# A change to a kernel

A Trainium2 kernel in Tile. Each change is traced through the code before it is run; then its result is given, and at the end why.

## The inputs

From the reference program:

~~~python
D_MODEL = 2048
BATCH = 1
SEQ = 512
DEPTH = 1
DEC_BATCH = 8
DEC_SEQ = 4
PAST_LEN = 2048
PAGE_SIZE = 128
ATTN_WIDTH = D_MODEL // 2
HEAD_DIM = 64
N_HEADS = ATTN_WIDTH // HEAD_DIM
DILATED_PATTERNS = ((128, 1), (512, 4), (2048, 16))
MAX_WINDOW = max(w for w, _ in DILATED_PATTERNS)
POOL_WIDTH = D_MODEL - ATTN_WIDTH
POOL_WINDOWS = (2, 4, 8, 16)
N_POOL_GROUPS = len(POOL_WINDOWS)
POOL_GROUP_WIDTH = POOL_WIDTH // N_POOL_GROUPS
POOL_HIST = max(POOL_WINDOWS) - 1
MIX_WIDTH = ATTN_WIDTH + POOL_WIDTH
IN_WIDTH = 4 * ATTN_WIDTH + 2 * POOL_WIDTH
BLOCK = 128
EPS = 1e-6
ATTN_SCALE = HEAD_DIM ** -0.5
kernel_name = "hymba_dilated_window_pool_hybrid_step"
_drawn_inputs = setup_inputs
def setup_inputs(seed: int = 0) -> dict:
    key = jax.random.key(seed)
    ks = jax.random.split(key, 12)
    buf = min(MAX_WINDOW, PAST_LEN)
    f32 = jnp.float32
    x_prompt = jax.random.normal(ks[0], (BATCH, SEQ, D_MODEL), f32)
    x_sample = jax.random.normal(ks[1], (DEC_BATCH, DEC_SEQ, D_MODEL), f32)
    cache_k = jax.random.normal(ks[2], (DEPTH, DEC_BATCH, buf, N_HEADS, HEAD_DIM), f32)
    cache_v = jax.random.normal(ks[3], (DEPTH, DEC_BATCH, buf, N_HEADS, HEAD_DIM), f32)
    state_pool = jax.random.normal(ks[4], (DEPTH, DEC_BATCH, POOL_HIST, POOL_WIDTH), f32)
    norm_g = 1.0 + 0.02 * jax.random.normal(ks[5], (DEPTH, D_MODEL), f32)
    w_in = jax.random.normal(ks[6], (DEPTH, D_MODEL, IN_WIDTH), f32) * D_MODEL ** -0.5
    w_pool = jax.random.normal(ks[7], (DEPTH, N_POOL_GROUPS, POOL_GROUP_WIDTH, POOL_GROUP_WIDTH), f32) * POOL_GROUP_WIDTH ** -0.5
    pool_scale = 1.0 + 0.02 * jax.random.normal(ks[8], (DEPTH, POOL_WIDTH), f32)
    w_out = jax.random.normal(ks[9], (DEPTH, MIX_WIDTH, D_MODEL), f32) * MIX_WIDTH ** -0.5
    final_norm_g = 1.0 + 0.02 * jax.random.normal(ks[10], (D_MODEL,), f32)
    return {"x_prompt": x_prompt, "x_sample": x_sample, "cache_k": cache_k, "cache_v": cache_v,
            "state_pool": state_pool, "norm_g": norm_g, "w_in": w_in, "w_pool": w_pool,
            "pool_scale": pool_scale, "w_out": w_out, "final_norm_g": final_norm_g}
def setup_inputs(seed=0):
    import zlib
    import numpy as np
    out = dict(_drawn_inputs(seed))
    spreads = {}
    factors = {'norm_g': 2.737, 'pool_scale': 8.0, 'final_norm_g': 2.863}
    for name, (base, spread) in spreads.items():
        noise = np.random.default_rng([zlib.crc32(name.encode()), seed]).standard_normal(out[name].shape)
        drawn = base * np.exp(spread * noise) if base else spread * noise
        out[name] = __import__('jax').numpy.asarray(drawn.astype(out[name].dtype))
    for name, factor in factors.items():
        out[name] = (out[name] * factor).astype(out[name].dtype)
    return out
~~~

## The kernel

This version passes the check below. Lines that stand in the diff are not repeated here, as marked.

~~~python
from contextlib import ExitStack
import numpy as np
import concourse.bass as bass
import concourse.tile as tile
from concourse import mybir
from concourse._compat import with_exitstack
F32 = mybir.dt.float32
F32R = mybir.dt.float32r
AF = mybir.ActivationFunctionType
ALU = mybir.AluOpType
AX = mybir.AxisListType
PSUM = bass.MemoryType.PSUM
D = 2048
NP = 512
NB, NS = 8, 4
NT = NP + NB * NS
HALF = NT // 2
DT = D // 128
W = 1024
ROWS = 2048
EPS = 1e-6
# ... lines 22 to 27 stand in the diff
C_OH = 964
C_RC = 996
# ... lines 30 to 40 stand in the diff
    late = ExitStack()
    ctx.enter_context(late)
# ... lines 43 to 66 stand in the diff
    gcol = c[:, C_G:C_G + DT]
    order = []
    for p in range(8):
        order += [("q", p), ("k", p), ("v", p), ("g", p)]
    for g in range(4):
        order += [("u", 2 * g), ("u", 2 * g + 1), ("p", 2 * g), ("p", 2 * g + 1)]
    base = {"q": 0, "k": 8, "v": 16, "g": 24, "u": 32, "p": 40}
    gpe = 2048 // GS
    src = []
    for kind, i in order:
        src += [w_in[base[kind] + i, :, a * GS:(a + 1) * GS] for a in range(gpe)]
    n_in = len(src)
# ... lines 79 to 88 stand in the diff
            wL[n] = wp.tile([128, GS], F32R, name="wL", bufs=2)
            act.activation(wH[n], raw[n], AF.Copy)
            dve.tensor_tensor(wL[n], raw[n], wH[n].bitcast(F32), ALU.subtract)
    w_load(0)
    xH = [per.tile([128, NT], F32R, name=f"xH{d}") for d in range(DT)]
    xL = [per.tile([128, NT], F32R, name=f"xL{d}") for d in range(DT)]
    acc = at.tile([128, NT], F32, name="acc", tag="sil", bufs=2)
    rstd = per.tile([128, NT], F32, name="rstd")
    xr = {}
    def x_load(d):
        xr[d] = at.tile([128, NT], F32, name="xr", tag="PT", bufs=3)
        sp.dma_start(xr[d], xT[:, d, :])
    def x_split(d):
        act.activation(xH[d], xr[d], AF.Copy, scale=gcol[:, d:d + 1])
        dve.scalar_tensor_tensor(xL[d], xr[d], gcol[:, d:d + 1], xH[d].bitcast(F32), ALU.mult, ALU.subtract)
# ... lines 104 to 110 stand in the diff
    pool.memset(ones, 1.0)
    exph = per.tile([128, 1], F32, name="exph")
    pool.memset(exph, -0.5)
    zero = per.tile([128, 1], F32, name="zero")
    pool.memset(zero, 0.0)
    def pow_rstd(dst, s, n):
        pool.tensor_scalar(dst, s, 1.0 / D, EPS, op0=ALU.mult, op1=ALU.add)
        pool.tensor_tensor(dst, dst, exph[:n].to_broadcast(list(dst.shape)), ALU.pow)
    def rstd_rows():
        b = bank()
        for t in range(5):
            n = 128 if t < 4 else 32
            pe.matmul(b[:n, t:t + 1], acc[:, 128 * t:128 * t + n], ones, start=True, stop=True)
        r5 = per.tile([128, 5], F32, name="r5")
        dve.memset(r5, 1.0)
        dve.tensor_copy(r5[:, 0:4], b[:, 0:4])
        dve.tensor_copy(r5[:32, 4:5], b[:32, 4:5])
        pow_rstd(r5, r5, 128)
        b2 = bank()
        for t in range(4):
            pe.transpose(b2[:, 128 * t:128 * t + 128], r5[:, t:t + 1].to_broadcast([128, 128]), ident)
        dve.tensor_copy(rstd[:, 0:512], b2)
        b3 = bank()
# ... lines 134 to 140 stand in the diff
    PA = per.tile([128, 412], F32, name="PA")
    pool.memset(PA, 0.0)
    pr = {}
    qd = {}
    def quad(Q):
        if Q not in qd:
            r = sa.tile([64, 256], F32, name="kvnew", bufs=2)
            qd[Q] = dict(
                q=sa.tile([64, 256], F32R, name="qm", bufs=2),
                k=r[0:32],
                v=r[32:64],
                sil=sa.tile([128, 2, 32], F32, name="silS", bufs=2),
                ready=set(),
            )
        return qd[Q]
    def scaled(ps, neg=None, tag="zr", bufs=2):
        z = slot(tag, bufs)
        for h in range(2):
            s = slice(h * HALF, (h + 1) * HALF)
            if neg is None:
                dve.tensor_tensor(z[:, s], ps[h], rstd[:, s], ALU.mult)
            else:
                dve.scalar_tensor_tensor(z[:, s], ps[h], neg, rstd[:, s], ALU.mult, ALU.mult)
        return z
    def sample_rows(z):
        b = bank()
        pe.transpose(b[0:32, 0:128], z[:, NP:NT], ident)
# ... lines 168 to 192 stand in the diff
            o, n = 64 * s, 64 - 64 * s
# ... lines 194 to 252 stand in the diff
                S = bank()
# ... lines 254 to 306 stand in the diff
        else:
            sp.dma_start(t[0:96], cache[b, 1536:1920, cols].rearrange("(a r) e -> a r e", r=4))
            t2 = sa.tile([128, 256], F32, name="kvc", bufs=2)
            sp.dma_start(t2, cache[b, 1920:2048, cols])
            kvt[n] = (t, t2)
    def kv_store(n):
        Q, kv, b, h = halves[n]
        out = (ks, vs)[kv]
        cols = slice(256 * Q, 256 * Q + 256)
        t = kvt[n]
        if h == 0:
            sp.dma_start(out[b, 0:1520, cols].rearrange("(a r) e -> a r e", r=16)[:, 12:16, :], t[0][1:96])
# ... lines 319 to 432 stand in the diff
        hist[cb] = at.tile([128, NB, 15], F32, name="hist", bufs=2)
        sp.dma_start(hist[cb].rearrange("p b t -> p (b t)"), stT[:, 120 * cb:120 * cb + 120])
    def ev_u(cb, ps):
        g = cb // 2
        w = 2 << g
        U = slot("qS", 2)
# ... lines 439 to 464 stand in the diff
                                 US[:, :, 15:19], ALU.mult, ALU.subtract)
# ... lines 466 to 488 stand in the diff
            pH, pL = pg[g][k]
            ws = slice(256 * k + 128 * d, 256 * k + 128 * d + 128)
            for n, (a, b) in enumerate(((h, pH), (h, pL), (l, pH))):
# ... lines 492 to 504 stand in the diff
    evac = {"q": ev_q, "k": ev_k, "v": ev_v, "g": ev_g, "u": ev_u, "p": ev_p}
    bulk = []
    for b in range(NB):
        for a in range(6):
            for s_, d_ in ((ck, ks), (cv, vs)):
                lo = 256 * a
# ... lines 511 to 516 stand in the diff
                sp.dma_start(*bulk[bulk_n[0]])
                bulk_n[0] += 1
    mixH, mixL = {}, {}
    def mix_split(e, k):
        m = mixA[e] if e < 8 else mixP[e - 8]
        mixH[e] = per.tile([128, NT], F32R, name=f"xH{k}")
# ... lines 523 to 529 stand in the diff
    w_split(0)
    last = len(order) - 1
    spg = 16 // gpe
    for eb, (kind, i) in enumerate(order):
        ps = [pm.tile([128, 512], F32, name="mm")[:, :HALF] for _ in range(2)]
        for d in range(DT):
            n, r = divmod(eb * DT + d, spg)
            if eb == 0:
                if d + 2 < DT:
                    x_load(d + 2)
                x_split(d)
            if r == 0:
                w_load(n + 2)
                w_split(n + 1)
            ws = slice(128 * r, 128 * r + 128)
            for m, (a, b) in enumerate(((wH[n], xH[d]), (wH[n], xL[d]), (wL[n], xH[d]))):
                for h in range(2):
                    pe.matmul(ps[h], a[:, ws], b[:, h * HALF:(h + 1) * HALF], start=(d == 0 and m == 0),
                              stop=(d == DT - 1 and m == 2))
            if eb == 0 and d == DT - 1:
                kv_advance(0)
# ... lines 551 to 586 stand in the diff
                    pe.matmul(acc5[t], a[:, 128 * t:128 * t + 128], b[:, ws], start=(e == 0 and m == 0),
                              stop=(e == 15 and m == 2))
            if e % 4 == 3:
                for j in range(4):
                    n2, r2 = divmod(n_in * epg + cc * 16 + e - 3 + j, epg)
                    pe.matmul(acc5[4][32 * j:32 * j + 32], mixS[:, e - 3 + j],
                              raw[n2][:, 512 * r2:512 * r2 + 512], start=(e == 3), stop=(e == 15),
                              skip_group_check=True, tile_position=(0, 32 * j))
        for t in range(4):
            dve.tensor_tensor(xt[t][:, cols], acc5[t], xt[t][:, cols], ALU.add)
# ... lines 597 to 612 stand in the diff
    out = np.zeros((128, C_N), f)
    out[:, C_ID:C_ID + 128] = np.eye(128, dtype=f)
    def nbias(delta):
        n = (delta <= 128).astype(int) + ((delta % 4 == 0) & (delta <= 512)) + ((delta % 16 == 0) & (delta <= 2048))
        n = np.where(delta >= 0, n, 0)
        return np.where(n > 0, -np.log(np.maximum(n, 1)), MASKED).astype(f)
    p = np.arange(128)[:, None]
    out[:, C_NBP:C_NBP + NP] = nbias(384 + p - np.arange(NP)[None, :])
    i = (p // 4) % 4
    row = np.arange(96)[None, :]
    j = np.arange(4)[None, :]
    out[:, C_NBS:C_NBS + 96] = nbias(ROWS + i - (16 * row + i))
    out[:, C_NBS + 96:C_NBS + 192] = nbias(ROWS + i - (1536 + 4 * row + i))
    out[:, C_NBS + 192:C_NBS + 196] = nbias(i - j)
    out[:, C_NBS + 196:C_NBS + 324] = nbias(ROWS + i - (1920 + np.arange(128)[None, :]))
    out[:64, C_OH:C_OH + 32] = (np.arange(64)[:, None] % 32 == np.arange(32)[None, :])
    for g in range(4):
        out[:, C_RC + 16 * g:C_RC + 16 * g + 16] = 1.0 / np.arange(1, 17, dtype=f)
    return out
_OUTS = [("y", (NT, D)), ("kpT", (W, NP)), ("vpT", (W, NP)), ("ppT", (128, 120)), ("ks", (NB, ROWS, W)),
         ("vs", (NB, ROWS, W)), ("psT", (128, 960))]
def kernel(**inputs):
    import concourse.bacc as _bacc
    import concourse.tile as _tile
    from concourse import mybir as _mybir
    from concourse.bass_utils import run_bass_kernel_spmd as _run
    a = {k: np.asarray(v) for k, v in inputs.items()}
    x = np.concatenate([a["x_prompt"].reshape(NP, D), a["x_sample"].reshape(NB * NS, D)])
    cst = _constants()
    cst[:, C_G:C_G + DT] = a["norm_g"].reshape(DT, 128).T
    cst[:, C_PS:C_PS + 8] = a["pool_scale"].reshape(8, 128).T
    ins = {
        "xT": x.T.reshape(DT, 128, NT).transpose(1, 0, 2),
        "xtok": x,
        "ck": a["cache_k"].reshape(NB, ROWS, W),
        "cv": a["cache_v"].reshape(NB, ROWS, W),
        "stT": a["state_pool"].reshape(NB, 15, 8, 128).transpose(3, 2, 0, 1).reshape(128, 960),
        "w_in": a["w_in"].reshape(DT, 128, 48, 128).transpose(2, 1, 0, 3).reshape(48, 128, 2048),
        "w_pool": a["w_pool"].reshape(4, 2, 128, 256).transpose(2, 0, 1, 3).reshape(128, 2048),
        "w_out": a["w_out"].reshape(16, 128, 4, 512).transpose(2, 1, 0, 3).reshape(4, 128, 8192),
        "cst": cst,
        "fg": a["final_norm_g"].reshape(D),
    }
    nc = _bacc.Bacc("TRN2", target_bir_lowering=False, num_devices=1)
    arrays, args = {}, []
    for name, v in ins.items():
        v = np.ascontiguousarray(v)
        arrays[f"in_{name}_dram"] = v
        args.append(nc.dram_tensor(f"in_{name}_dram", v.shape, _mybir.dt.from_np(v.dtype), kind="ExternalInput").ap())
    for name, shape in _OUTS:
        args.append(nc.dram_tensor(f"out_{name}_dram", shape, _mybir.dt.float32, kind="ExternalOutput").ap())
    with _tile.TileContext(nc) as tc:
        kernel_body(tc, *args)
    r = _run(nc, [arrays], core_ids=[0])
    o = {name: r.results[0][f"out_{name}_dram"] for name, _ in _OUTS}
    return (
        o["y"][:NP].reshape(1, NP, D),
        o["y"][NP:].reshape(NB, NS, D),
        np.ascontiguousarray(o["kpT"].T).reshape(1, 1, NP, 16, 64),
        np.ascontiguousarray(o["vpT"].T).reshape(1, 1, NP, 16, 64),
        np.ascontiguousarray(o["ppT"].reshape(128, 8, 15).transpose(2, 1, 0)).reshape(1, 1, 15, W),
        o["ks"].reshape(1, NB, ROWS, 16, 64),
        o["vs"].reshape(1, NB, ROWS, 16, 64),
        np.ascontiguousarray(o["psT"].reshape(128, 8, NB, 15).transpose(2, 3, 1, 0)).reshape(1, NB, 15, W),
    )
~~~

## The check

Each version is built for the chip and then run in the instruction-level simulator with its race detector on. The run must end, and the outputs must be finite and agree with the reference within bounds. A version can fail by a data race, a semaphore race, a deadlock, NaN or inf, wrong values, a read of memory that it has not written, or a refusal by the build. The simulator fills memory that was never written with NaN and refuses most reads of bytes that still belong to an earlier tile. Tile gives a tile its slot at its first write; tiles of one tag take their slots in the order in which the code first writes them, while other ready work may be reordered; a deadlock over slots is found when the kernel is built.

## Change 1, to the kernel above

~~~diff
--- before.py
+++ after.py
@@ -22,6 +22,8 @@
 BIG = 3.0e38
 MASKED = 1.0e30
 GS = 1024
+KV_BUFS = 4
+KV_LAG = 5.0
 C_ID = 0
 C_NBP = 128
 C_NBS = 640
@@ -30,11 +32,43 @@
 C_G = 1060
 C_PS = 1076
 C_N = 1084
+class Paced:
+    def __init__(self, eng, now, cost):
+        self.eng, self.now, self.cost, self.t = eng, now, cost, 0.0
+    def __getattr__(self, name):
+        f = getattr(self.eng, name)
+        def call(*args, **kw):
+            self.t = max(self.t, self.now()) + self.cost(name, args, kw)
+            return f(*args, **kw)
+        return call
+def _free(ap):
+    n = 1
+    for d in ap.shape[1:]:
+        n *= d
+    return n
+def _pe_cost(name, args, kw):
+    n = _free(args[0])
+    if name == "transpose":
+        return 0.11
+    if args[1].dtype == F32R:
+        return max(n, 256) / 2400
+    t = 4 * max(n, 64) / 2400
+    return t / 4 if kw.get("tile_position") is not None else t / (2 if args[1].shape[-1] == 64 else 1)
+def _dve_cost(name, args, kw):
+    n = _free(args[1] if name == "tensor_reduce" else args[0])
+    fast = name in ("tensor_scalar", "tensor_copy") and args[1].space != PSUM
+    return 0.07 + n / (1920 if fast else 960)
+def _act_cost(name, args, kw):
+    return 0.06 if name == "dma_start" else 0.2 + _free(args[0]) / 1200
 @with_exitstack
 def kernel_body(ctx: ExitStack, tc: tile.TileContext, xT, xtok, ck, cv, stT, w_in, w_pool, w_out,
                            cst, fg, y, kpT, vpT, ppT, ks, vs, psT):
     nc = tc.nc
-    pe, act, dve, pool, sp = nc.tensor, nc.scalar, nc.vector, nc.gpsimd, nc.sync
+    sp = nc.sync
+    pe = Paced(nc.tensor, lambda: 0.0, _pe_cost)
+    act = Paced(nc.scalar, lambda: pe.t, _act_cost)
+    dve = Paced(nc.vector, lambda: pe.t, _dve_cost)
+    pool = Paced(nc.gpsimd, lambda: pe.t, lambda name, args, kw: 0.1 + _free(args[0]) / 430)
     ctx.enter_context(tc.manual_schedule())
     per = ctx.enter_context(tc.tile_pool(name="per", bufs=1))
     wp = ctx.enter_context(tc.tile_pool(name="wp", bufs=1))
@@ -43,24 +77,40 @@
     at = late.enter_context(tc.tile_pool(name="at", bufs=1))
     sa = late.enter_context(tc.tile_pool(name="sa", bufs=1))
     pm = late.enter_context(tc.tile_pool(name="pm", bufs=4, space=PSUM))
-    px = late.enter_context(tc.tile_pool(name="px", bufs=3, space=PSUM))
+    px = late.enter_context(tc.tile_pool(name="px", bufs=2, space=PSUM))
     po = late.enter_context(tc.tile_pool(name="po", bufs=1, space=PSUM))
     def bank(shape=(128, 512)):
-        return px.tile(list(shape), F32, name="aux", bufs=3)
+        return px.tile(list(shape), F32, name="aux", bufs=2)
     def slot(tag, bufs, dt=F32, cols=NT):
         return at.tile([128, cols], dt, name=tag, tag=tag, bufs=bufs)
-    tasks = []
-    clock = [0]
-    def spawn(gen, delay=0):
-        tasks.append([clock[0] + delay, gen])
+    tasks, fillers = [], []
+    def spawn(gen, delay=0.0):
+        tasks.append([pe.t + delay, gen])
+    def resume(t):
+        try:
+            w = next(t[1])
+        except StopIteration:
+            return False
+        t[0] = w if callable(w) else pe.t + (w or 0.0)
+        return True
+    def due(t):
+        return t[0]() if callable(t[0]) else t[0] <= pe.t
     def tick():
-        clock[0] += 1
         for t in list(tasks):
-            if t[0] <= clock[0]:
-                try:
-                    t[0] = clock[0] + (next(t[1]) or 1)
-                except StopIteration:
-                    tasks.remove(t)
+            if due(t) and not resume(t):
+                tasks.remove(t)
+        for t in list(fillers):
+            n = 0
+            while n < 4 and due(t):
+                n += 1
+                if not resume(t):
+                    fillers.remove(t)
+                    break
+    def after(*engines):
+        t = max(e.t for e in engines) + 0.25
+        return lambda: pe.t >= t
+    def idle(e, slack=0.2):
+        return lambda: e.t <= pe.t + slack
     c = per.tile([128, C_N], F32, name="cst")
     sp.dma_start(c, cst)
     ident = c[:, C_ID:C_ID + 128]
@@ -79,10 +129,14 @@
     for cc in range(4):
         src += [w_out[cc, :, a * GS:(a + 1) * GS] for a in range(8192 // GS)]
     raw, wH, wL = {}, {}, {}
+    fin = []
     def w_load(n):
         if n < len(src) and n not in raw:
-            raw[n] = wp.tile([128, GS], F32, name="raw", bufs=3)
-            act.dma_start(raw[n], src[n])
+            if n < n_in + 2:
+                raw[n] = wp.tile([128, GS], F32, name="raw", bufs=3)
+            else:
+                raw[n] = fin[0].tile([128, GS], F32, name="raw2", bufs=4)
+            (act if n < n_in else sp).dma_start(raw[n], src[n])
     def w_split(n):
         if n < len(src) and n not in wH:
             wH[n] = wp.tile([128, GS], F32R, name="wH", bufs=2)
@@ -104,7 +158,7 @@
         if d == 0:
             pool.tensor_tensor(acc, xr[d], xr[d], ALU.mult)
         else:
-            sq = at.tile([128, NT], F32, name="sq", tag="P", bufs=2)
+            sq = at.tile([128, NT], F32, name="sq", tag="sc", bufs=2)
             pool.tensor_tensor(sq, xr[d], xr[d], ALU.mult)
             pool.tensor_tensor(acc, acc, sq, ALU.add)
     ones = per.tile([128, 1], F32, name="ones")
@@ -134,7 +188,13 @@
         pe.transpose(b3[:, 0:32], r5[:32, 4:5].to_broadcast([32, 128]), ident[:32, :32])
         dve.tensor_copy(rstd[:, 512:544], b3[:, 0:32])
     mixA = [per.tile([128, NP], F32, name=f"mixA{i}") for i in range(8)]
-    mixP = [per.tile([128, NP], F32, name=f"mixP{i}") for i in range(8)]
+    mixP = {}
+    spare = {"P": (2, 3, 4, 5), "tmp": (6, 7)}
+    used = {"P": 0, "tmp": 0}
+    def lent(name):
+        k = spare[name][used[name] % len(spare[name])]
+        used[name] += 1
+        return per.tile([128, NP], F32, name=name, tag=f"mixP{k}")
     mixS = per.tile([128, 16, 32], F32, name="mixS")
     oh = per.tile([64, 32], F32R, name="oh")
     dve.tensor_copy(oh, c[0:64, C_OH:C_OH + 32])
@@ -168,25 +228,35 @@
         return b[0:32, 0:128]
     def ev_q(p, ps):
         z = scaled(ps, -0.125)
+        yield after(dve)
+        yield lambda: scored[0] >= p - 1
+        Q, a = divmod(p, 2)
+        b = sample_rows(z)
         st = []
         for s in range(2):
             o, n = 64 * s, 64 - 64 * s
             t = slot("qS", 2, F32R)
             act.activation(t[o:o + 64, :NP], z[o:o + 64, :NP], AF.Copy)
-            dve.tensor_tensor(t[n:n + 64, :NP], z[o:o + 64, :NP], t[o:o + 64, :NP].bitcast(F32), ALU.subtract)
             st.append(t)
+        yield after(act, pe)
+        for s in range(2):
+            o, n = 64 * s, 64 - 64 * s
+            dve.tensor_tensor(st[s][n:n + 64, :NP], z[o:o + 64, :NP], st[s][o:o + 64, :NP].bitcast(F32),
+                              ALU.subtract)
         pr[p] = dict(qS=st)
-        yield 1
-        Q, a = divmod(p, 2)
-        b = sample_rows(z)
-        yield 1
         qm = quad(Q)["q"]
         cols = slice(128 * a, 128 * a + 128)
         act.activation(qm[0:32, cols], b, AF.Copy)
         dve.tensor_tensor(qm[32:64, cols], b, qm[0:32, cols].bitcast(F32), ALU.subtract)
+        if a == 1:
+            yield after(dve)
+            quad(Q)["ready"].add("q")
     def ev_k(p, ps):
         z = scaled(ps)
+        yield after(dve)
         sp.dma_start(kpT[128 * p:128 * p + 128, :], z[:, :NP])
+        Q, a = divmod(p, 2)
+        b = sample_rows(z)
         st = []
         kL = slot("kL", 1, F32R)
         for s in range(2):
@@ -194,59 +264,66 @@
             t = slot("kHH", 2, F32R)
             act.activation(t[o:o + 64, :NP], z[o:o + 64, :NP], AF.Copy)
             dve.tensor_copy(t[n:n + 64, :NP], z[o:o + 64, :NP])
-            dve.tensor_tensor(kL[o:o + 64, :NP], z[o:o + 64, :NP], t[o:o + 64, :NP].bitcast(F32), ALU.subtract)
             st.append(t)
+        dve.tensor_copy(quad(Q)["k"][:, 128 * a:128 * a + 128], b)
+        yield after(act)
+        for s in range(2):
+            o, n = 64 * s, 64 - 64 * s
+            dve.tensor_tensor(kL[o:o + 64, :NP], z[o:o + 64, :NP], st[s][o:o + 64, :NP].bitcast(F32), ALU.subtract)
         pr[p].update(kHH=st, kL=kL)
-        yield 1
-        Q, a = divmod(p, 2)
-        b = sample_rows(z)
-        yield 1
-        dve.tensor_copy(quad(Q)["k"][:, 128 * a:128 * a + 128], b)
+        spawn(prompt_scores(p), 1.0)
+        spawn(prompt_values(p), 2.0)
         if a == 1:
+            yield after(dve)
+            quad(Q)["ready"].add("k")
+            kv_new()
             for bb in range(NB):
                 sp.dma_start(ks[bb, 2044:2048, 256 * Q:256 * Q + 256], quad(Q)["k"][4 * bb:4 * bb + 4])
-            quad(Q)["ready"].add("k")
     def ev_v(p, ps):
         z = scaled(ps)
+        yield after(dve)
         sp.dma_start(vpT[128 * p:128 * p + 128, :], z[:, :NP])
-        yield 1
+        yield lambda: valued[0] >= p - 1
         b = bank()
         for j in range(4):
             pe.transpose(b[:, 128 * j:128 * j + 128], z[:, 128 * j:128 * j + 128], ident)
         Q, a = divmod(p, 2)
         b2 = sample_rows(z)
-        yield 1
+        yield after(pe)
         vt = slot("vt", 1)
         act.activation(vt[:, :NP], b, AF.Copy)
         dve.tensor_copy(quad(Q)["v"][:, 128 * a:128 * a + 128], b2)
         pr[p]["vt"] = vt
+        yield after(act, dve)
         if a == 1:
+            quad(Q)["ready"].add("v")
+            kv_new()
             for bb in range(NB):
                 sp.dma_start(vs[bb, 2044:2048, 256 * Q:256 * Q + 256], quad(Q)["v"][4 * bb:4 * bb + 4])
-            quad(Q)["ready"].add("v")
-        spawn(prompt_pair(p), 1)
     def silu(ps):
-        z = scaled(ps, tag="sil", bufs=2)
+        z = scaled(ps, 0.5, tag="sil", bufs=2)
+        yield after(dve)
         e = slot("e", 1)
-        act.activation(e, z, AF.Exp, scale=-1.0)
-        yield 1
-        dve.tensor_scalar(e, e, 1.0, None, op0=ALU.add)
-        dve.reciprocal(e, e)
-        dve.tensor_tensor(z, z, e, ALU.mult)
+        act.activation(e, z, AF.Tanh)
+        yield after(act)
+        dve.scalar_tensor_tensor(z, e, 1.0, z, ALU.add, ALU.mult)
         return z
     def ev_g(p, ps):
         z = yield from silu(ps)
+        yield after(dve)
         Q, a = divmod(p, 2)
         act.activation(quad(Q)["sil"][:, a], z[:, NP:NT], AF.Copy)
         if a == 1:
             quad(Q)["ready"].add("g")
         pr[p]["sil"] = z
-    def prompt_pair(p):
+    scored = [-1]
+    def prompt_scores(p):
         st = pr[p]
-        O = po.tile([128, NP], F32, name="O")
+        st["P"] = {}
         for i in range(4):
             nk = 128 * (i + 1)
             qs = slice(128 * i, 128 * i + 128)
+            yield lambda: len(st["P"]) < 2
             Ss = []
             for s in range(2):
                 o = 64 * s
@@ -254,53 +331,77 @@
                 pe.matmul(S[:, :nk], st["qS"][s][:, qs], st["kHH"][s][:, :nk], start=True, stop=False)
                 pe.matmul(S[:, :nk], st["qS"][s][o:o + 64, qs], st["kL"][o:o + 64, :nk], start=False, stop=True)
                 Ss.append(S)
-            yield 1
+            if i == 3:
+                scored[0] = p
+            yield after(pe)
             Ps, ns = [], []
             for s in range(2):
-                P = slot("P", 2)
-                n = at.tile([128, 4], F32, name="n", bufs=4)
+                P = lent("P")
+                n = at.tile([128, 4], F32, name="n", bufs=6)
                 dve.tensor_tensor_reduce(P[:, :nk], Ss[s][:, :nk], c[:, C_NBP + NP - nk:C_NBP + NP], 1.0, BIG,
                                          ALU.add, ALU.min, n[:, 0:1])
-                act.activation(P[:, :nk], P[:, :nk], AF.Exp, bias=n[:, 0:1], scale=-1.0, accum_out=n[:, 1:2])
                 Ps.append(P)
                 ns.append(n)
-            yield 1
+                yield after(dve)
+                act.activation(P[:, :nk], P[:, :nk], AF.Exp, bias=n[:, 0:1], scale=-1.0, accum_out=n[:, 1:2])
             for s in range(2):
+                if s == 1:
+                    yield after(act)
                 dve.reciprocal(ns[s][:, 2:3], ns[s][:, 1:2])
                 dve.tensor_scalar(Ps[s][:, :nk], Ps[s][:, :nk], ns[s][:, 2:3], None, op0=ALU.mult)
-            yield 2
+            yield after(dve)
+            st["P"][i] = Ps
+    def prompt_values(p):
+        st = pr[p]
+        for i in range(4):
+            nk = 128 * (i + 1)
+            qs = slice(128 * i, 128 * i + 128)
+            yield lambda: i in st["P"]
+            Ps = st["P"][i]
             Ts = []
             for s in range(2):
                 T = bank()
                 for j in range(i + 1):
                     pe.transpose(T[:, 128 * j:128 * j + 128], Ps[s][:, 128 * j:128 * j + 128], ident)
                 Ts.append(T)
-            yield 1
+            del st["P"][i]
+            yield after(pe)
             PTs = [slot("PT", 3) for s in range(2)]
             act.activation(PTs[0][:, :nk], Ts[0][:, :nk], AF.Copy)
-            dve.tensor_copy(PTs[1][:, :nk], Ts[1][:, :nk])
-            yield 2
+            act.activation(PTs[1][:, :nk], Ts[1][:, :nk], AF.Copy)
+            yield after(act)
+            yield lambda: "vt" in st
+            if i == 0:
+                O = po.tile([128, NP], F32, name="O")
             for j in range(i + 1):
                 for s in range(2):
                     pe.matmul(O[64 * s:64 * s + 64, qs], st["vt"][:, 128 * j + 64 * s:128 * j + 64 * s + 64],
                               PTs[s][:, 128 * j:128 * j + 128], start=(j == 0), stop=(j == i),
                               skip_group_check=True)
-        while "sil" not in st:
-            yield 1
-        yield 1
+        yield lambda: "sil" in st
+        yield after(pe)
         dve.tensor_tensor(mixA[p], O, st["sil"][:, :NP], ALU.mult)
-        del pr[p]
-    halves = [(Q, kv, b, h) for Q in range(4) for kv in range(2) for b in range(NB) for h in range(2)]
+        valued[0] = p
+    valued = [-1]
+    units = [(0, 0, b) for b in range(NB)]
+    for Q in range(3):
+        units.append((Q + 1, 0, 0))
+        for b in range(NB):
+            units.append((Q, 1, b))
+            if b + 1 < NB:
+                units.append((Q + 1, 0, b + 1))
+    units += [(3, 1, b) for b in range(NB)]
+    halves = [u + (h,) for u in units for h in range(2)]
     at_half = {k: n for n, k in enumerate(halves)}
     kvt = {}
-    kv_state = [0, 0]
+    kv_state = [0, 0, 0]
+    kv_time = {}
     def kv_load(n):
-        if n >= len(halves):
-            return
         Q, kv, b, h = halves[n]
         cache = (ck, cv)[kv]
         cols = slice(256 * Q, 256 * Q + 256)
-        t = sa.tile([128, NS, 256], F32, name="kv", bufs=4)
+        t = sa.tile([128, NS, 256], F32, name="kv", bufs=KV_BUFS)
+        kv_time[n] = pe.t
         if h == 0:
             sp.dma_start(t[0:96], cache[b, 0:1536, cols].rearrange("(a r) e -> a r e", r=16)[:, 0:4, :])
             kvt[n] = (t,)
@@ -319,114 +420,139 @@
         else:
             sp.dma_start(out[b, 1532:1916, cols].rearrange("(a r) e -> a r e", r=4), t[0][0:96])
             sp.dma_start(out[b, 1916:2044, cols], t[1])
-    AHEAD = 3
+    def kv_new():
+        while kv_state[2] < kv_state[0]:
+            Q, kv, b, h = halves[kv_state[2]]
+            if Q not in qd or "kv"[kv] not in qd[Q]["ready"]:
+                break
+            if h == 1:
+                r = qd[Q]["kv"[kv]]
+                sp.dma_start(kvt[kv_state[2]][0][96:100], r[4 * b:4 * b + 4, None, :].to_broadcast([4, NS, 256]))
+            kv_state[2] += 1
     def kv_advance(n):
-        while kv_state[0] < min(n + AHEAD + 1, len(halves)):
+        while kv_state[0] < min(n + KV_BUFS, len(halves)):
             kv_load(kv_state[0])
             kv_state[0] += 1
-        while kv_state[1] < min(n + AHEAD, kv_state[0]):
+            kv_new()
+        while kv_state[1] < min(n + KV_BUFS - 1, kv_state[0]):
             kv_store(kv_state[1])
             kv_state[1] += 1
-    def new_rows(n, kv, Q, b):
-        r = quad(Q)["kv"[kv]]
-        sp.dma_start(kvt[n][0][96:100], r[4 * b:4 * b + 4, None, :].to_broadcast([4, NS, 256]))
+    def ready(Q, what):
+        return lambda: Q in qd and what in qd[Q]["ready"]
+    QBs, SCs, sampled, qb_n = {}, {}, set(), [0, 0]
+    def sample_queries():
+        for Q in range(4):
+            yield ready(Q, "q")
+            for b in range(NB):
+                for i in (0, 2):
+                    yield lambda: qb_n[0] - qb_n[1] < 2
+                    qb_n[0] += 1
+                    B = bank((128, 2, 256))
+                    for i2 in range(2):
+                        r = 4 * b + i + i2
+                        pe.matmul(B[:, i2], oh[:, r:r + 1].to_broadcast([64, 128]), qd[Q]["q"], start=True, stop=True)
+                    yield after(pe)
+                    QB = sa.tile([128, 2, 256], F32, name="QB", bufs=2)
+                    act.activation(QB, B, AF.Copy)
+                    yield after(act)
+                    QBs[Q, b, i] = QB
     def sample_all():
-        for Q in range(4):
-            yield from sample_quad(Q)
-    def until(Q, what):
-        while Q not in qd or what not in qd[Q]["ready"]:
-            yield 1
-    def sample_quad(Q):
-        yield from until(Q, "k")
-        q = quad(Q)
-        SC = sa.tile([128, 3, 128], F32, name="SC", bufs=1)
-        for b in range(NB):
-            QB = sa.tile([128, NS, 256], F32, name="QB", bufs=1)
-            for h in range(2):
-                B = bank((128, 2, 256))
-                for i2 in range(2):
-                    r = 4 * b + 2 * h + i2
-                    pe.matmul(B[:, i2], oh[:, r:r + 1].to_broadcast([64, 128]), q["q"], start=True, stop=True)
-                yield 1
-                act.activation(QB[:, 2 * h:2 * h + 2], B, AF.Copy)
-            for h in range(2):
-                n = at_half[Q, 0, b, h]
-                kv_advance(n)
-                if h == 1:
-                    new_rows(n, 0, Q, b)
-                yield 1
-                t = kvt.pop(n)
-                for part in range(len(t)):
-                    nr = 128 if part else (96, 100)[h]
-                    seg = h + part
-                    for i in (0, 2):
-                        tmp = sa.tile([128, 2, 256], F32, name="tmp", tag="tmp", bufs=1)
-                        kt = t[part][:nr, None, :].to_broadcast([nr, 2, 256]) if part else t[0][:nr, i:i + 2]
-                        dve.tensor_tensor(tmp[:nr], kt, QB[:nr, i:i + 2], ALU.mult)
+        pieces = []
+        def reduce_last():
+            if pieces:
+                dve.tensor_reduce(*pieces.pop(0), AX.X, ALU.add)
+        for Q, kv, b in units:
+            n = at_half[Q, kv, b, 0]
+            kv_advance(n)
+            if kv == 0:
+                yield ready(Q, "k")
+                if b == 0:
+                    SCs[Q] = sa.tile([128, 3, 128], F32, name="SC", bufs=1)
+                yield lambda: pe.t > kv_time[n + 1] + KV_LAG
+                (tA,), (tB, tC) = kvt.pop(n), kvt.pop(n + 1)
+                for i in (0, 2):
+                    yield lambda: (Q, b, i) in QBs
+                    QB = QBs.pop((Q, b, i))
+                    for seg, nr, t in ((0, 96, tA), (1, 100, tB), (2, 128, tC)):
+                        yield idle(pool)
+                        tmp = lent("tmp").rearrange("p (i e) -> p i e", i=2)
+                        kt = t[:nr, None, :].to_broadcast([nr, 2, 256]) if seg == 2 else t[:nr, i:i + 2]
+                        pool.tensor_tensor(tmp[:nr], kt, QB[:nr], ALU.mult)
+                        reduce_last()
                         lo = 16 * b + 4 * i
-                        dve.tensor_reduce(SC[:nr, seg, lo:lo + 8],
-                                          tmp[:nr].rearrange("p i (h d) -> p (i h) d", d=64), AX.X, ALU.add)
-                        yield 1
-        yield from until(Q, "v")
-        yield from until(Q, "g")
-        n0 = at_half[Q, 1, 0, 0]
-        kv_advance(n0 - 1)
-        T = bank()
-        lo = 0
-        for seg, nr in enumerate((96, 100, 128)):
-            pe.transpose(T[:, lo:lo + nr], SC[:nr, seg], ident[:nr, :nr])
-            lo += nr
-        yield 1
-        sb = sa.tile([128, 324], F32, name="sb", bufs=1)
-        n = at.tile([128, 4], F32, name="n", bufs=4)
-        dve.tensor_tensor_reduce(sb, T[:, :324], c[:, C_NBS:C_NBS + 324], 1.0, BIG, ALU.add, ALU.min, n[:, 0:1])
-        act.activation(sb, sb, AF.Exp, bias=n[:, 0:1], scale=-1.0, accum_out=n[:, 1:2])
-        yield 1
-        dve.reciprocal(n[:, 2:3], n[:, 1:2])
-        dve.tensor_scalar(sb, sb, n[:, 2:3], None, op0=ALU.mult)
-        yield 1
-        T = bank()
-        lo = 0
-        for seg, nr in enumerate((96, 100, 128)):
-            pe.transpose(T[:nr, 128 * seg:128 * seg + 128], sb[:, lo:lo + nr], ident)
-            lo += nr
-        yield 1
-        dve.tensor_copy(PA[:96, 0:128], T[:96, 0:128])
-        dve.tensor_copy(PA[:100, 128:256], T[:100, 128:256])
-        act.activation(PA[:, 256:384], T[:, 256:384], AF.Copy)
-        yield 1
-        for b2 in range(0, NB, 2):
-            O = bank((128, 2, 256))
-            for b in (b2, b2 + 1):
-                nA, nB = at_half[Q, 1, b, 0], at_half[Q, 1, b, 1]
-                kv_advance(nA)
-                kv_advance(nB)
-                new_rows(nB, 1, Q, b)
-                yield 3
-                tA, (tB, tC) = kvt.pop(nA)[0], kvt.pop(nB)
-                Ob = O[:, b - b2]
+                        pieces.append((SCs[Q][:nr, seg, lo:lo + 8], tmp[:nr].rearrange("p i (h d) -> p (i h) d", d=64)))
+                    qb_n[1] += 1
+                if b == NB - 1:
+                    yield after(pool)
+                    reduce_last()
+                    spawn(sample_softmax(Q))
+                    yield lambda: Q in softened
+            else:
+                yield lambda: Q in sampled
+                yield ready(Q, "v")
+                yield ready(Q, "g")
+                yield lambda: pe.t > kv_time[n + 1] + KV_LAG
+                (tA,), (tB, tC) = kvt.pop(n), kvt.pop(n + 1)
+                if b % 2 == 0:
+                    O = po.tile([128, 2, 256], F32, name="OS", bufs=1)
+                Ob = O[:, b % 2]
                 for seg, t, nr, m in ((2, tC, 128, 32), (0, tA, 96, 4), (1, tB, 100, 4)):
                     for i in range(NS):
                         lo = 128 * seg + 16 * b + 4 * i
                         pe.matmul(Ob[32 * i:32 * i + m], PA[:nr, lo:lo + m], t if seg == 2 else t[:nr, i],
                                   start=(seg == 2), stop=(seg == 1), skip_group_check=True,
                                   tile_position=(0, 32 * i))
-                yield 3
-            ov = sa.tile([128, 512], F32, name="ov", tag="tmp", bufs=1)
-            act.activation(ov, O.rearrange("p a b -> p (a b)"), AF.Copy)
-            yield 1
-            T = bank()
-            for m in range(4):
-                pe.transpose(T[:, 128 * m:128 * m + 128], ov[:, 128 * m:128 * m + 128], ident)
-            yield 1
-            for s in range(2):
-                lo = 64 * s
-                o4 = mixS[lo:lo + 64, 2 * Q:2 * Q + 2, 4 * b2:4 * b2 + 8]
-                for bb in range(2):
-                    Tb = T[lo:lo + 64, 256 * bb + s:256 * bb + 256]
-                    Tap = bass.AP(tensor=Tb.tensor, offset=Tb.offset, ap=[Tb.ap[0], [130, 2], [32, 4]])
-                    dve.tensor_tensor(o4[:, :, 4 * bb:4 * bb + 4], Tap,
-                                      q["sil"][lo:lo + 64, :, 4 * (b2 + bb):4 * (b2 + bb) + 4], ALU.mult)
+                if b % 2 == 1:
+                    spawn(sample_out(Q, b - 1, O))
+        reduce_last()
+    softened = set()
+    def sample_softmax(Q):
+        SC = SCs.pop(Q)
+        yield after(dve)
+        T = bank()
+        lo = 0
+        for seg, nr in enumerate((96, 100, 128)):
+            pe.transpose(T[:, lo:lo + nr], SC[:nr, seg], ident[:nr, :nr])
+            lo += nr
+        softened.add(Q)
+        yield after(pe)
+        sb = sa.tile([128, 324], F32, name="sb", bufs=1)
+        n = at.tile([128, 4], F32, name="n", bufs=6)
+        dve.tensor_tensor_reduce(sb, T[:, :324], c[:, C_NBS:C_NBS + 324], 1.0, BIG, ALU.add, ALU.min, n[:, 0:1])
+        yield after(dve)
+        act.activation(sb, sb, AF.Exp, bias=n[:, 0:1], scale=-1.0, accum_out=n[:, 1:2])
+        yield after(act)
+        dve.reciprocal(n[:, 2:3], n[:, 1:2])
+        dve.tensor_scalar(sb, sb, n[:, 2:3], None, op0=ALU.mult)
+        yield after(dve)
+        T = bank()
+        lo = 0
+        for seg, nr in enumerate((96, 100, 128)):
+            pe.transpose(T[:nr, 128 * seg:128 * seg + 128], sb[:, lo:lo + nr], ident)
+            lo += nr
+        yield after(pe)
+        act.activation(PA[:96, 0:128], T[:96, 0:128], AF.Copy)
+        act.activation(PA[:100, 128:256], T[:100, 128:256], AF.Copy)
+        act.activation(PA[:, 256:384], T[:, 256:384], AF.Copy)
+        yield after(act)
+        sampled.add(Q)
+    def sample_out(Q, b2, O):
+        yield after(pe)
+        ov = sa.tile([128, 512], F32, name="ov", bufs=1)
+        act.activation(ov, O.rearrange("p a b -> p (a b)"), AF.Copy)
+        yield after(act)
+        T = bank()
+        for m in range(4):
+            pe.transpose(T[:, 128 * m:128 * m + 128], ov[:, 128 * m:128 * m + 128], ident)
+        yield after(pe)
+        for s in range(2):
+            lo = 64 * s
+            o4 = mixS[lo:lo + 64, 2 * Q:2 * Q + 2, 4 * b2:4 * b2 + 8]
+            for bb in range(2):
+                Tb = T[lo:lo + 64, 256 * bb + s:256 * bb + 256]
+                Tap = bass.AP(tensor=Tb.tensor, offset=Tb.offset, ap=[Tb.ap[0], [130, 2], [32, 4]])
+                dve.tensor_tensor(o4[:, :, 4 * bb:4 * bb + 4], Tap,
+                                  qd[Q]["sil"][lo:lo + 64, :, 4 * (b2 + bb):4 * (b2 + bb) + 4], ALU.mult)
     pg = {}
     hist = {}
     def hist_load(cb):
@@ -439,26 +565,28 @@
         US = sa.tile([128, NB, 19], F32, name="US", bufs=1)
         dve.memset(U[:, 0:15], 0.0)
         hist_load(cb)
-        act.activation(US[:, :, 0:15], hist[cb], AF.Copy)
         dve.tensor_tensor(U[:, 15:15 + HALF], ps[0], rstd[:, 0:HALF], ALU.mult)
         dve.tensor_tensor(U[:, 15 + HALF:15 + NP], ps[1][:, :NP - HALF], rstd[:, HALF:NP], ALU.mult)
         dve.tensor_tensor(US[:, :, 15:19], ps[1][:, NP - HALF:HALF].rearrange("p (b t) -> p b t", b=NB),
                           rstd[:, NP:NT].rearrange("p (b t) -> p b t", b=NB), ALU.mult)
-        yield 1
+        yield 3.0
+        act.activation(US[:, :, 0:15], hist[cb], AF.Copy)
         sp.dma_start(ppT[:, 15 * cb:15 * cb + 15], U[:, NP:NP + 15])
         st = at.tile([128, NB, 15], F32, name="hist", bufs=2)
         act.activation(st, US[:, :, 4:19], AF.Copy)
         sp.dma_start(psT[:, 120 * cb:120 * cb + 120], st.rearrange("p b t -> p (b t)"))
+        yield after(act)
         a, aS = U, US
         for k in range(g + 1):
             sh = 1 << k
-            b = slot("P", 2)
+            b = slot("sc", 2)
             bS = sa.tile([128, NB, 19], F32, name="bS", bufs=2)
             lo = 2 * sh - 1
+            yield idle(dve)
             dve.tensor_tensor(b[:, lo:527], a[:, lo:527], a[:, lo - sh:527 - sh], ALU.add)
             dve.tensor_tensor(bS[:, :, lo:19], aS[:, :, lo:19], aS[:, :, lo - sh:19 - sh], ALU.add)
             a, aS = b, bS
-            yield 1
+        yield idle(dve)
         z = slot("kL", 1)
         dve.scalar_tensor_tensor(z[:, :NP], a[:, 15:527], 1.0 / w, U[:, 15:527], ALU.mult, ALU.subtract)
         dve.scalar_tensor_tensor(z[:, NP:NT].rearrange("p (b t) -> p b t", b=NB), aS[:, :, 15:19], 1.0 / w,
@@ -466,23 +594,26 @@
         f = at.tile([128, 16], F32, name="fix", bufs=1)
         dve.tensor_tensor(f[:, :w - 1], a[:, 15:15 + w - 1], c[:, C_RC + 16 * g:C_RC + 16 * g + w - 1], ALU.mult)
         dve.tensor_tensor(z[:, :w - 1], f[:, :w - 1], U[:, 15:15 + w - 1], ALU.subtract)
-        yield 1
+        if cb % 2 == 0:
+            r = slot("vt", 1)
+            sp.dma_start(r[:, :512], w_pool[:, 512 * g:512 * g + 512])
+        yield after(dve)
         pH, pL = slot("PT", 3, F32R), slot("zr", 2, F32R)
         act.activation(pH, z, AF.Copy)
+        yield after(act)
         dve.tensor_tensor(pL, z, pH.bitcast(F32), ALU.subtract)
         pg.setdefault(g, []).append((pH, pL))
         if cb % 2 == 0:
-            r = slot("vt", 1)
-            sp.dma_start(r[:, :512], w_pool[:, 512 * g:512 * g + 512])
-            yield 4
+            yield 4.0
             h, l = slot("kHH", 2, F32R), slot("kHH", 2, F32R)
             act.activation(h[:, :512], r[:, :512], AF.Copy)
+            yield after(act)
             dve.tensor_tensor(l[:, :512], r[:, :512], h[:, :512].bitcast(F32), ALU.subtract)
             pg[g, "w"] = (h, l)
     def pool_out(cb, sil):
         g, d = divmod(cb, 2)
-        while len(pg.get(g, [])) < 2 or (g, "w") not in pg:
-            yield 1
+        yield lambda: len(pg.get(g, [])) == 2 and (g, "w") in pg
+        yield after(dve)
         h, l = pg[g, "w"]
         ps = [pm.tile([128, 512], F32, name="mm")[:, :HALF] for _ in range(2)]
         for k in range(2):
@@ -492,13 +623,12 @@
                 for hf in range(2):
                     pe.matmul(ps[hf], a[:, ws], b[:, hf * HALF:(hf + 1) * HALF], start=(k == 0 and n == 0),
                               stop=(k == 1 and n == 2))
-        yield 1
+        yield after(pe)
         sc = c[:, C_PS + cb:C_PS + cb + 1]
+        mixP[cb] = per.tile([128, NP], F32, name=f"mixP{cb}", tag=f"mixP{cb}")
         dve.scalar_tensor_tensor(mixP[cb][:, :HALF], ps[0], sc, sil[:, :HALF], ALU.mult, ALU.mult)
         dve.scalar_tensor_tensor(mixP[cb][:, HALF:NP], ps[1][:, :NP - HALF], sc, sil[:, HALF:NP], ALU.mult, ALU.mult)
         dve.scalar_tensor_tensor(mixS[:, 8 + cb], ps[1][:, NP - HALF:], sc, sil[:, NP:NT], ALU.mult, ALU.mult)
-        done.add(cb)
-    done = set()
     def ev_p(cb, ps):
         z = yield from silu(ps)
         yield from pool_out(cb, z)
@@ -511,6 +641,7 @@
                 bulk.append((d_[b, lo:lo + 256].rearrange("(a r) e -> a (r e)", r=16)[:, 0:12 * W],
                              s_[b, lo:lo + 256].rearrange("(a r) e -> a (r e)", r=16)[:, 4 * W:16 * W]))
     bulk_n = [0]
+    bulk_t = [0.0]
     def bulk_some(n=1):
         for _ in range(n):
             if bulk_n[0] < len(bulk):
@@ -523,7 +654,8 @@
         mixL[e] = per.tile([128, NT], F32R, name=f"xL{k}")
         act.activation(mixH[e][:, :NP], m, AF.Copy)
         dve.tensor_tensor(mixL[e][:, :NP], m, mixH[e][:, :NP].bitcast(F32), ALU.subtract)
-    spawn(sample_all())
+    fillers.append([0.0, sample_queries()])
+    fillers.append([0.0, sample_all()])
     x_load(0)
     w_load(1)
     x_load(1)
@@ -551,36 +683,41 @@
             if eb == 1 and d == 4:
                 rstd_rows()
             tick()
-            step = eb * DT + d
-            if (32 <= step < 100 and step % 4 == 0) or (step > 600 and step % 4 == 0):
+            if (22 < pe.t < 70 or not fillers) and pe.t > bulk_t[0]:
                 bulk_some()
+                bulk_t[0] = pe.t + 2.6
             if eb == last and 2 <= d < 10:
                 mix_split(d - 2, d - 2)
-        spawn(evac[kind](i, ps), 1 if eb else 6)
-    while tasks:
+        spawn(evac[kind](i, ps), 0.4 if eb else 5.0)
+    print("end of projections", pe.t, dve.t, act.t, len(tasks), len(fillers), kv_state, len(halves))
+    while tasks or fillers:
+        pe.t += 0.2
         tick()
     late.close()
-    fin = ctx.enter_context(tc.tile_pool(name="fin", bufs=1))
+    fo = ctx.enter_context(tc.tile_pool(name="fin", bufs=1))
+    fin.append(fo)
     pf = ctx.enter_context(tc.tile_pool(name="pf", bufs=8, space=PSUM))
-    fgb = fin.tile([128, D], F32, name="fgb")
-    xt = [fin.tile([128, D], F32, name=f"xt{t}") for t in range(5)]
+    w_load(n_in + 2)
+    fgb = fo.tile([128, D], F32, name="fgb")
+    xt = [fo.tile([128, D], F32, name=f"xt{t}") for t in range(5)]
+    rows = [128, 128, 128, 128, 32]
     for t in range(5):
-        nr = 128 if t < 4 else 32
-        sp.dma_start(xt[t][:nr], xtok[128 * t:128 * t + nr])
+        sp.dma_start(xt[t][:rows[t]], xtok[128 * t:128 * t + rows[t]])
     sp.dma_start(fgb, bass.AP(tensor=fg.tensor, offset=fg.offset, ap=[[0, 128], [1, D]]))
-    ss = fin.tile([128, 5, 4], F32, name="ss")
+    ss = fo.tile([128, 5, 4], F32, name="ss")
     epg = GS // 512
+    left = len(bulk) - bulk_n[0]
     for cc in range(4):
         acc5 = [pf.tile([128, 512], F32, name="acc5") for _ in range(5)]
         cols = slice(512 * cc, 512 * cc + 512)
         for e in range(16):
             n, r = divmod(n_in * epg + cc * 16 + e, epg)
             if r == 0:
-                w_load(n + 2)
+                w_load(n + 3)
                 w_split(n + 1)
             if cc == 0 and 8 + e < 16:
                 mix_split(8 + e, 8 + e)
-            bulk_some()
+            bulk_some(1 + (cc * 16 + e < left - 56))
             ws = slice(512 * r, 512 * r + 512)
             for t in range(4):
                 for m, (a, b) in enumerate(((mixH[e], wH[n]), (mixH[e], wL[n]), (mixL[e], wH[n]))):
@@ -597,16 +734,20 @@
         for j in range(4):
             dve.tensor_tensor(xt[4][:32, cols], acc5[4][32 * j:32 * j + 32], xt[4][:32, cols], ALU.add)
         for t in range(5):
-            nr = 128 if t < 4 else 32
-            junk = fin.tile([128, 512], F32, name="junk", bufs=1)
+            nr = rows[t]
+            junk = fo.tile([128, 512], F32, name="junk", bufs=2)
             act.activation(junk[:nr], xt[t][:nr, cols], AF.Square, accum_out=ss[:nr, t, cc:cc + 1])
+            dve.tensor_tensor(xt[t][:nr, cols], xt[t][:nr, cols], fgb[:nr, cols], ALU.mult)
     bulk_some(len(bulk))
     for t in range(5):
-        nr = 128 if t < 4 else 32
-        r = fin.tile([128, 2], F32, name="rf", bufs=2)
+        nr = rows[t]
+        r = fo.tile([128, 2], F32, name="rf", bufs=5)
         dve.tensor_reduce(r[:nr, 0:1], ss[:nr, t], AX.X, ALU.add)
         pow_rstd(r[:nr, 1:2], r[:nr, 0:1], nr)
-        dve.scalar_tensor_tensor(xt[t][:nr], xt[t][:nr], r[:nr, 1:2], fgb[:nr], ALU.mult, ALU.mult)
+        if t % 2:
+            act.activation(xt[t][:nr], xt[t][:nr], AF.Copy, scale=r[:nr, 1:2])
+        else:
+            dve.tensor_scalar(xt[t][:nr], xt[t][:nr], r[:nr, 1:2], None, op0=ALU.mult)
         sp.dma_start(y[128 * t:128 * t + nr], xt[t][:nr])
 def _constants():
     f = np.float32
~~~

### Trace

1. The hunks in order.
 - Constants `KV_BUFS = 4`, `KV_LAG = 5.0`; class `Paced` wraps the engines and keeps a modelled time used only while emitting.
 - PSUM pools: `px` goes from 3 to 2 buffers; `po` keeps "O" and gains "OS".
 - Scheduler: `tasks`, `fillers`, `due`, `resume`, `after`, `idle`.
 - `w_load`: tag "raw" up to `n_in + 2`, then "raw2" in pool `fin`, loaded from SP.
 - `sq` moves from tag "P" to "sc"; `mixP` becomes lazy, with its tags lent as "P" and "tmp".
 - `ev_q`, `ev_k`, `ev_v`, `silu`, `ev_g`: reordered; silu becomes tanh.
 - `prompt_pair` splits into `prompt_scores` and `prompt_values`.
 - Sample part: `units`, `kv_new`, `sample_queries`, `sample_all`, `sample_softmax`, `sample_out`; the product moves to GpSimd.
 - `ev_u`, `pool_out`, bulk copies, main loop, final phase.

2. PSUM banks. `pm` holds tag "mm" with 4, `px` 2, `po` "O" 1 and "OS" 1. 4+2+2 = 8 banks of 2 KiB, which is exact. "OS" is [128, 2, 256] fp32 = 2048 bytes, one bank. After `late.close()` `pf` takes 8. The space closes.

3. `Paced.__getattr__` returns a call wrapper for any engine attribute. `act.dma_start(raw[n], src[n])` costs 0.06 through `_act_cost`. `_pe_cost` reads `args[1].dtype`: for `pe.matmul(b, acc, ones, start=...)` three positionals exist. `_free` loops `ap.shape[1:]`; operands are tiles or APs, and a tile such as `wH[n]` is passed whole. Whether a tile object has `.shape`, `.dtype` and `.space` is a builder matter; the old code already calls `list(dst.shape)` on `r5`, a whole tile, so `.shape` exists. `args[1].space` is read only for `tensor_scalar` and `tensor_copy`; `dve.tensor_copy(rstd[:, 0:512], b2)` passes a tile, `r5[:, 0:4], b[:, 0:4]` an AP. The printed lines do not define `.space`; no finding is taken from it. `dve.memset(r5, 1.0)`: name is not fast, so `args[1]` is not touched.

4. Engine legality. GpSimd `tensor_tensor(tmp[:nr], kt, QB[:nr])` reads `t` (SBUF), `QB` (SBUF, evacuated by ACT) and writes `tmp` in `per`. No PSUM. The broadcast `kt` for seg 2 is [128, 2, 256]; for seg 0 and 1, `t[:nr, i:i+2]` is [nr, 2, 256]. `QB` is now [128, 2, 256] per (b, i), and row `r = 4*b + i + i2` matches. `lent("tmp")` is [128, 512], rearranged to i=2, e=256. Shapes agree.

5. Is the manual schedule a concern? `tc.manual_schedule()` was there before, so engine order is emission order. The risk is a cycle: an instruction emitted on an in-order queue that waits for a slot whose release comes later on the same queue. The rotating tags below are checked for a first write emitted before the old tile's last access.

6. Tag "P" ring over `mixP2..5`. In `prompt_scores`, two P tiles per i, guarded by `len(st["P"]) < 2`. At i=0: slots 2, 3, stored as `st["P"][0]`. At i=1: 4, 5, stored; then i=2 waits until `prompt_values` deletes one entry, which occurs after its transposes are emitted. So tile i+2 reuses i's buffers after their reads. Across pairs: `st["P"]` is new for pair p+1, so its i=0 may be emitted while pair p still holds i=2 and i=3. Pair p's i=2 used 2, 3 and i=3 used 4, 5. Pair p+1's i=0 takes 2, 3 before values(p) i=2 transposes if scores run ahead. Does something prevent that? `ev_q(p+1)` needs `scored >= p`; `spawn(prompt_scores(p+1), 1.0)` sits in `ev_k(p+1)`. Blocks q, k, v, g per pair each take 16*6 matmuls of 272 columns, 0.113 µs each, about 10.9 µs; so ev_k(p+1) comes about 43 µs after ev_k(p). Values(p) blocks on "vt" in st only after transposes and PT writes, at i=0; vt comes from `ev_v(p)`, about 11 µs after ev_k(p), itself gated on `valued[0] >= p - 1`. With ample slack, values(p) finishes about 15 to 20 µs after its vt, before about 43 µs. The final gate "sil" comes from `ev_g(p)`, about 22 µs after ev_k(p), and concerns the mixA product. So the ring closes by timing, and an order inversion would have to arise from DVE or ACT model delay beyond about 20 µs.

7. In `prompt_values` i=1, PTs take "PT" (3 slots): old tile first used. Tiles are read by O matmuls emitted in the same step. At i=0 two PTs are held waiting for "vt". Other users of "PT": `xr` (first block) and `pH` in ev_u. `pg` holds pH pairs: for g, two pH from cb=2g and 2g+1 stay until both pool_outs of g have read them. Three slots, two held by g; the first pH of g+1 takes the third, the second reuses g's first. ev_u(2(g+1)+1) comes after ev_p of g by two blocks, about 22 µs. Order u, u, p, p, u, u: pool_out(2g+1) is emitted shortly after its block; ev_u(2g+3) emits pH a block or two later. Same for "zr" pL with 2 slots: pL of cb 2g+2 reuses pL of 2g, read last in pool_out(2g+1). ev_p(2g+1) is spawned 0.4 after its block and waits silu; ev_u(2g+2) starts a block later and needs 3.0 more. The first write there follows pool_out(2g+1) by about 10 µs. Closed if the tasks keep pace.

8. "kHH" with 2 slots holds h, l per g; the next h is made by ev_u(2g+2) after `yield 4.0`, after pool_out(2g+1). "vt" holds `r`, written by DMA; previous readers h, l are emitted earlier. At the first u block, pair 7's last values must have read `vt`, and `z = slot("kL")` must follow pair 7's score reads: u0 ends about 11 µs after the g block, well after ev_k(7) by 33 µs. "zr" at g=0: pair 7's z tiles in ev_v were read earlier. These close on the same pacing.

9. `mixP[cb]` takes tag `mixP{cb}` at first write in `pool_out`. For cb=2..5 the prior holder is a P tile of pair 7, done by then. For cb=6, 7 the holder is a "tmp" used by `sample_all`. Tag mixP6 is also used by `lent("tmp")`; if the sample part were still running when `pool_out(6)` is emitted, mixP[6] would be overwritten by a later tmp, or rather that tmp would wait for mixP[6]'s release, which `mix_split(14, ...)` reads only in the final phase. Is the filler finished by then? Sixty-four unit-pieces of work: K units are 4*8 = 32, each with 6 GpSimd products of 512 elements costing 0.1 + 512/430 = 1.29 µs, 7.74 µs per unit, 248 µs in all. V units cost GpSimd nothing. Total projections: 48 blocks of about 10.9 µs = 522 µs plus transposes and attention on PE, perhaps 600 µs. K of Q=3 needs k of pair 7, block 29, about 330+ µs plus extra. The units interleave (Q+1, K) with (Q, V), so Q=3's K units come after ready(3, "k").

10. What remains after ready(3,"k"): (3,0,0) at about block 30, then V of Q=2 alternating with 7 K units, then softmax and 8 V units. A unit is also paced by `kv_time[n+1] + KV_LAG`. With KV_BUFS = 4, two units (4 halves) are in flight; the load of the next pair comes at `kv_advance(n)`, so each unit takes at least about 5 µs, or half that when two are loaded ahead. Thirty units at 5 to 8 µs give at most about 220 µs. From block 30 to pool_out(6), at block 46, PE time is 16 * 10.9 = 175 µs plus sample matmuls: each V unit has 12 fp32 matmuls at 256 columns and tile_position, 0.107 each. The last tmp use is at the last K unit (3,0,7), fifteen units after block 30. Seven K at 7.74 plus eight V at up to 5 µs is about 95 µs, before block 46. So tmp is done before mixP[6].

11. K-tile loads and release. `kv_advance(n)` loads up to n+4 halves exclusive, i.e. n..n+3, where n is the first half of the unit in progress; tiles n-2, n-1 were popped and read earlier. `kv` has 4 slots, so loads n+2, n+3 reuse n-2, n-1, whose reads (GpSimd or PE) and stores are emitted before. Stores run to `min(n+3, kv_state[0])`: halves up to n+2, leaving n+3 pending; it is stored next time. Tile n+3 is not reused before n+2's call. "kvc" has 2 slots: h=1 halves n+1 and n+3. Good. After the last unit n=126, n+3 = 129 > 128, so kv_state[1] reaches 128 and every half is stored.

12. New rows. `kv_new` sends rows 96:100 into the tile once "k" or "v" is ready, in order; it breaks otherwise and resumes from ev_k/ev_v. For unit (1,0,0) loaded before (0,1,*): `halves` order puts it at index 16, loaded when n=14. If K of Q=1 is not ready, kv_new stalls there, and (0,1,0) at index 18 is behind it. The unit (1,0,0) itself yields ready(1,"k"), and `ev_k` calls kv_new right after adding "k". For V, unit waits ready(Q,"v"), and ev_v adds and calls kv_new. Does `kvt` pop precede a kv_new access to it? The pop occurs after readiness, and kv_new ran then in order. The store reads `t[0][0:96]`; new rows are 96:100, disjoint.

13. `kvnew` (2 bufs) and the sub-tile `quad(Q)` at Q+2: kv_new for V of Q must precede the first write of Q+2. quad(Q+2)'s first writes are in ev_q(2Q+4) to `qm`, and to `kvnew` in ev_k(2Q+4). V units of Q must be finished by about 8 blocks after v of Q, with V new rows broadcast on load. `silS` is likewise written in ev_g(2Q+4) and read by sample_out(Q). Q=0 K starts after ev_k(1), block 5, about 65 µs; K(0) 8 units end near 65 + 65 = 130. V(0) starts with (1,0,0), which waits ready(1,"k"), block 13 (about 160 µs). Then V(0) with K(1) alternate, 16 units of 5 to 8 µs, about 100 µs, ending near 265. ev_k(4) is block 17, about 205 to 220 µs. So kvnew slot of Q=0 is reused at block 17 while (0,1,7) new rows may not have been sent.

14. That case needs following. ev_k(4) emits `dve.tensor_copy(quad(2)["k"]...)`, waiting for the release of kvnew(0), which includes the SP DMA for (0,1,7) emitted later. That DMA's halves are loaded only after kv slots free, which needs GpSimd products, whose "tmp" tiles are released by DVE `tensor_reduce` emitted after the blocked DVE copy. 15. Pace of that stretch. Pairs cost PE 43.6 µs of projection, about 8 µs of scores, transposes and O products, plus about 7 µs of sample work, roughly 58 µs per four blocks. From ev_k(3) (end of block 13) to ev_k(4) (end of block 17) is thus about 58 µs; step 13's clock left out this extra PE work, but the four-block distance is what counts. `(0,1,7)`'s halves are loaded by `kv_advance(n)` of unit (1,0,7), after seven K units of at least 7.74 µs each: 54 µs. The halves of K unit b+1 are loaded at the kv_advance of V unit b (`n + KV_BUFS`), so `pe.t > kv_time[n + 1] + KV_LAG` adds about 5 µs per round. Six or seven rounds make it about 85 to 90 µs, beyond 58.

16. Does anything hold ev_k(4) back? It yields only `after(dve)` before `dve.tensor_copy(quad(Q)["k"]...)`; ev_q's gate is `scored`, not the sample units. `kvnew` has `bufs=2`, so Q=2 needs Q=0's slot. The `kv_new` DMA of `r[4*b:4*b+4]` for (0,1,7), b=7, is emitted later. The cycle is: DVE copy waits for that DMA; the DMA fills a `kv` tile whose slot waits for GpSimd products of (1,0,b); these need "tmp" slots (two, mixP6 and mixP7) freed by `dve.tensor_reduce`, behind the copy on VectorE, which the Trainium skill's PSUM page gives as a strict FIFO queue. The suspicion follows through to a deadlock.

17. `silS` has the same shape: `ev_g(4)`, about 85 µs after block 13, takes Q=0's slot, while `sample_out(0, 6)` reads `qd[0]["sil"]` at about 100 µs. Remaining places: tanh form is right, since with z = x/2 the result is (tanh(z)+1)z = silu(x), and `rstd` scaling by 0.5 gives x/2. In the final phase, `xt` times `fgb` is applied after Square has read it, and `raw2` is first used at n = n_in + 2, after `fin` is filled. The `PA` write of softmax(Q+1) follows the V units of Q in emission.

18. Weighing: the values and legality show no fault. The one that is met first is the slot cycle of `kvnew`, found at build; it rests on an emission-time estimate of 85 against 58 µs, a wide margin, though a modelled one. Forecast: a deadlock over the `kvnew` slot.

Verdict before the run: it deadlocks (chance of passing: 24 in 100).

### Result

The version deadlocked.

~~~text
DeadlockException: Deadlock detected!
Tile kvnew_3562 (needed by I-3731, InstTensorCopy from kernel.py::42) is waiting for a slot of tag 'kvnew' (without tag= or offset=, a tile's tag is its name) of pool 'sa' (bufs=2); all of that tag's slots are held by kvnew_1927, kvnew_495.
Tile tmp_3747 (needed by I-3748, InstTensorTensor from kernel.py::42) is waiting for a slot of tag 'mixP6' of pool 'per' (bufs=1); all of that tag's slots are held by tmp_3702.
Tile QB_3767 (needed by I-3768, InstActivation from kernel.py::42) is waiting for a slot of tag 'QB' (without tag= or offset=, a tile's tag is its name) of pool 'sa' (bufs=2); all of that tag's slots are held by QB_3576, QB_3664.
Tile aux_3790 (needed by I-3791, InstMatmult from kernel.py::42) is waiting for a slot of tag 'aux' (without tag= or offset=, a tile's tag is its name) of pool 'px' (bufs=2); all of that tag's slots are held by aux_3722, aux_3758.
Tile kv_3817 (needed by I-3818, InstDMACopy from kernel.py::406) is waiting for a slot of tag 'kv' (without tag= or offset=, a tile's tag is its name) of pool 'sa' (bufs=4); all of that tag's slots are held by kv_3617, kv_3619, kv_3648, kv_3650.
If the tiles on a line above must be live at the same time, raise bufs= for their tag or give some of them another tag.
  line 805, in kernel: with _tile.TileContext(nc) as tc:
~~~

## Trying a fix

Steps 14 to 16 found this fault: `kvnew_3562`, needed by I-3731, is quad 2's tile; `kvnew_495` and `kvnew_1927` hold both slots. The `tmp`, `QB`, `aux` and `kv` lines follow from the blocked VectorE copy. Four quads need storage without reuse; step 17's `silS` needs a third slot.

~~~diff
--- before.py
+++ after.py
@@ -205,10 +205,15 @@
     def quad(Q):
         if Q not in qd:
-            r = sa.tile([64, 256], F32, name="kvnew", bufs=2)
+            if Q % 2 == 0:
+                r = sa.tile([128, 256], F32, name="kvnew", bufs=2)
+            else:
+                r = qd[Q - 1]["rows"]
+            o = 64 * (Q % 2)
             qd[Q] = dict(
                 q=sa.tile([64, 256], F32R, name="qm", bufs=2),
-                k=r[0:32],
-                v=r[32:64],
-                sil=sa.tile([128, 2, 32], F32, name="silS", bufs=2),
+                rows=r,
+                k=r[o:o + 32],
+                v=r[o + 32:o + 64],
+                sil=sa.tile([128, 2, 32], F32, name="silS", bufs=3),
                 ready=set(),
             )
~~~

Two 128-partition tiles hold all four quads, so no `kvnew` slot is reused and its bytes per partition stay the same. `silS` adds 256 bytes; the printed tiles total about 211.7 thousand of about 212,800 usable bytes. Its third slot is reused only at pair 7, long after quad 0's outputs. Quad 3's `qm` waits for quad 1's queries, about ten blocks of room. A hidden ring paced by modelled time, or tight space, is the remaining risk. Chance of passing: 77 in 100.

The patched version passed the check.

The pass confirms that quad 2's rows no longer wait for quad 0's, and that the printed layout fits; no chip ran it. The patch removes that slot wait and keeps the change's interleaving. "Four quads need storage without reuse" asks for more than this fault needs: by step 15's times a third slot would do, since quad 3's rows are first written at block 25, after quad 0's last rows are sent. The `silS` and `qm` slots are still reused, and their order still rests on pacing. The forecast says `silS`'s "third slot is reused only at pair 7": quad 3 takes quad 0's slot in `ev_g(6)`. "About ten blocks of room" for `qm` nearly spans readiness to reuse; step 15's times leave about five. The `silS` part is not proven alone.

## Why change 1 failed

The rule comes from the message and the check's terms: a tile waits at its first write until a slot of its tag is released, and the release follows the last use of the earlier tile. Under `tc.manual_schedule()` a wait cannot end when each release that could end it depends on work emitted behind it on the waiting queue. Before the change, one generator went through each quad's K and V parts before the next quad's, and K and V units of different quads did not alternate. Change 1 alternates them, so quad 0's rows are still to be read when quad 2's are first written.

On a chip. The build stops while the instructions are being ordered, so no program exists and nothing reaches a chip.

The trace in hindsight. Steps 14 to 16 decided it: `kvnew` with two slots, `ev_k(4)` on the DVE queue, and the chain through `tmp`, GpSimd and `kv`.

Step 3: "The printed lines do not define `.space`" leaves a doubt; the build got past it, as instruction I-3731 shows.

Step 10: "Thirty units" is false: from (3,0,0) there remain 8 K, 8 V of Q=2 and 8 V of Q=3, 24. Its "Seven K at 7.74 plus eight V" is false too: from (3,0,0) through (3,0,7) there are eight K and seven V units, about 97 µs, which leaves its conclusion as it was.

Step 13: "about 8 blocks after v of Q" is false: the second v block of Q is 8Q + 6 and the k block of pair 2Q + 4 is 8Q + 17, so the distance is 11 blocks.

Step 17: its sentence on `PA` is not secured by any gate: `units` puts (Q+1, 0, 7), which spawns softmax(Q+1), before (Q, 1, 7), so that order rests on pacing.

Steps 6 to 10, 13 and 15 rest on estimated times. The 7.74 µs per K unit follows from the cost that the code gives `pool`; the 8 and 7 µs of extra PE work in step 15 are estimates that it does not derive. Step 17's `silS` wait is not run alone; the patched version has three slots there.

To carry over. When a change moves a tile's last reads into a task paced separately from the one that writes the next tile of that tag, count how many tiles are live at the latest read, and check whether the waiting write blocks the queue that those reads depend on.
